# A change to a kernel

A Trainium2 kernel in Tile. Each change is traced through the code before it is run; then its result is given, and at the end why.

## The inputs

From the reference program:

~~~python
D_MODEL = 1024
BATCH = 1
SEQ = 256
DEPTH = 2
DEC_BATCH = 1
DEC_SEQ = 1024
PAST_LEN = 512
GRID_W = 64
N_MIXERS = 2
N_S5_LAYERS = (DEPTH + 1) // 2
N_ATTN_LAYERS = DEPTH // 2
GROUP_CH = 16
N_GROUPS = D_MODEL // GROUP_CH
STATE_DIM = 64
DT_MIN = 0.001
DT_MAX = 0.1
HEAD_DIM = 128
N_HEADS = D_MODEL // HEAD_DIM
N_KV_HEADS = 2
KV_REP = N_HEADS // N_KV_HEADS
D_Q = N_HEADS * HEAD_DIM
D_KV = N_KV_HEADS * HEAD_DIM
QKV_DIM = D_Q + 2 * D_KV
Q_BLOCK = 128
ROPE_THETA = 10000.0
AXIS_PAIRS = HEAD_DIM // 4
ATTN_SCALE = HEAD_DIM ** -0.5
D_FF = -(-8 * D_MODEL // (3 * 256)) * 256
DEEPNORM_ALPHA = (2.0 * DEPTH) ** 0.25
DEEPNORM_BETA = (8.0 * DEPTH) ** -0.25
LN_EPS = 1e-6
RMS_EPS = 1e-6
kernel_name = "hybrid_s5_gqa_prefix_diffusion_step"
~~~

The reference program's inputs, by name, type and shape:

~~~text
x_prompt: float32 [1, 256, 1024]
x_sample: float32 [1, 1024, 1024]
c: float32 [1, 1024]
cache_k: float32 [1, 1, 512, 2, 128]
cache_v: float32 [1, 1, 512, 2, 128]
state_s5: float32 [1, 1, 2, 2, 64, 64]
c_ctx: float32 [1024]
w_mod: float32 [2, 1024, 6144]
b_mod: float32 [2, 6144]
ln_g: float32 [2, 2, 1024]
ln_b: float32 [2, 2, 1024]
w_s5_in: float32 [1, 1024, 1024]
s5_a_re: float32 [1, 2, 64, 64]
s5_a_im: float32 [1, 2, 64, 64]
s5_log_dt: float32 [1, 2, 64]
s5_b_re: float32 [1, 2, 64, 64, 16]
s5_b_im: float32 [1, 2, 64, 64, 16]
s5_c_re: float32 [1, 2, 64, 16, 64]
s5_c_im: float32 [1, 2, 64, 16, 64]
s5_d: float32 [1, 1024]
w_s5_glu: float32 [1, 1024, 2048]
w_s5_out: float32 [1, 1024, 1024]
w_qkv: float32 [1, 1024, 1536]
q_norm_g: float32 [1, 128]
k_norm_g: float32 [1, 128]
w_o: float32 [1, 1024, 1024]
w_ffn_in: float32 [2, 1024, 5632]
w_ffn_out: float32 [2, 2816, 1024]
~~~

## The kernel

This version passes the check below. Parts that the changes do not touch are left out, as marked.

~~~python
import math
from contextlib import ExitStack
import concourse.bass as bass
import concourse.tile as tile
from concourse import mybir
F32 = mybir.dt.float32
F32R = mybir.dt.float32r
I32 = mybir.dt.int32
AF = mybir.ActivationFunctionType
ALU = mybir.AluOpType
AX = mybir.AxisListType
P = 128
D = 1024
KT = 8
# ... lines 15 to 19 left out
NF = FF // P
NG = 64
# ... lines 22 to 24 left out
class Kernel:
    def __init__(self, tc, I, O):
        self.tc, self.nc, self.I, self.O = tc, tc.nc, I, O
# ... lines 28 to 31 left out
    def page(self, dt=F32, shape=(P, 512)):
        return self.pages.tile(list(shape), dt, tag="pg", name=self.nm("pg"))
    def fm(self, dt, chunks=(0, 1, 2), x=None):
        x = x or [[None] * 3 for _ in range(KT)]
        for kt in range(KT):
# ... lines 37 to 44 left out
        return self.pages.tile([P, 256], dt, tag="hp", bufs=self.NHALF, name=self.nm("hp"))
# ... lines 46 to 61 left out
        return p.tile([P, 1024], F32, tag="wr", bufs=2 - (p is not self.wpools[0]), name=self.nm("wr"))
# ... lines 63 to 102 left out
        self.nc.vector.tensor_tensor(lo, src, hi.bitcast(F32), op=ALU.subtract)
    def consts(self):
        nc, I = self.nc, self.I
# ... lines 106 to 148 left out
    def gemv_fin(self, l, b, tp, vector=False):
        nc = self.nc
        m = self.mods[:, l, 4 * b:4 * b + 4, :]
        bias = self.bmod[:, l, 4 * b:4 * b + 4, None].to_broadcast([P, 4, 2])
# ... lines 153 to 163 left out
class S5(Kernel):
    def s5_load_poles(self):
        I = self.I
# ... lines 167 to 171 left out
        I, pr, po, ld = self.I, self.prm, self.prmo, self.nc.sync.dma_start
# ... lines 173 to 180 left out
    def s5_params(self):
# ... lines 182 to 207 left out
        are, aim = self.pa[:, 0, :], self.pa[:, 1, :]
# ... lines 209 to 223 left out
        h, h2 = tl("h"), tl("h2")
        v.tensor_scalar(h, r, 0.5, None, op0=ALU.mult)
        v.tensor_tensor(h2, h, h, op=ALU.mult)
# ... lines 227 to 368 left out
    def s5_u_load(self, pool, fb, both, bufs=3):
        nc = self.nc
        U = pool.tile([P, 8, 194], F32, tag="U", bufs=bufs, name=self.nm("U"))
# ... lines 372 to 380 left out
    def s5_in_table(self, u):
# ... lines 382 to 389 left out
        for ri in range(2):
# ... lines 391 to 393 left out
            for o, p, q, op in ((m1, a, x1, ALU.mult), (m2, b, x2, ALU.mult), (t[:, :, ri], m1, m2, ALU.add)):
                nc.vector.tensor_tensor(o, p, q, op=op)
                yield 0.6
        return t
    def s5_bb(self, k):
        x = self.psum((P, 16, 2, 16))
        self.nc.scalar.activation(x, self.BB[:, 16 * k:16 * k + 16], AF.Copy)
# ... lines 401 to 411 left out
    def s5_in_trans(self, t):
        nc = self.nc
        tin = self.inpool.tile([P, 8, P], F32, tag="tin", bufs=3, name=self.nm("tin"))
        for h in range(2):
# ... lines 416 to 419 left out
            nc.scalar.activation(tin[:, 4 * h:4 * h + 4, :].rearrange("p a b -> p (a b)"), ps, AF.Copy)
        return tin
    def s5_in(self, u, tin, U):
        nc = self.nc
        for k in range(4):
            ps = self.psum()
            g = 4 * (u % 2) + k
            for ri in range(2):
                w = tin[:, 2 * k + ri, :]
                o = ps[:, 161 * ri:161 * ri + 161]
                nc.tensor.matmul(o[0:64], w[:, 0:64], U[:, g, 33:194], start=True, stop=True, tile_position=(0, 0))
                nc.tensor.matmul(o[64:128], w[:, 64:128], U[:, g, 160::-1], start=True, stop=True,
                                 tile_position=(0, 64))
            nc.scalar.activation(self.X[u // 8][:, 4 * (u % 8) + k, :, 1:162],
                                 ps[:, 0:322].rearrange("p (r c) -> p r c", r=2), AF.Copy)
    def s5_scan(self, hf):
        v = self.nc.vector
        X = self.X[hf]
        H = NG // 2
        sm = self.sm[:, H * hf:H * hf + H]
        for s in range(128):
            m = 2 if s < 32 else 1
            cols = lambda r, o=0: X[:, :, r, s + o:s + o + 129 * (m - 1) + 1:129]
            al, t = slice(None), 0.07 + m * H / 960
            nxt = cols(al, 1)
            w = self.stmp.tile([P, 8 * H], F32, tag=f"sw{hf}", name=self.nm("sw"))[:, :4 * H * m]
            if self.dense:
                w = w.rearrange("p (g k r m) -> p g k r m", g=H, k=2, r=2)
                shp = [P, H, 2, 2, m]
                v.tensor_tensor(w, cols(al)[:, :, :, None, :].to_broadcast(shp),
                                sm[:, :, :, :, None].to_broadcast(shp), op=ALU.mult)
                yield t + 3 * m * H / 960
                a, b = w[:, :, 0], w[:, :, 1]
                v.tensor_tensor(a, a, nxt, op=ALU.add)
                yield t + m * H / 960
                v.tensor_tensor(nxt, a, b, op=ALU.add)
                yield t + m * H / 960
            else:
# ... lines 458 to 460 left out
                v.tensor_tensor(w[:, 0], cols(slice(None, None, -1)), f[:, :, 2:0:-1][:, :, :, None].to_broadcast(shp), op=ALU.mult)
                yield t + m * H / 960
                v.tensor_tensor(w[:, 1], cols(al), f[:, :, 0:4:3][:, :, :, None].to_broadcast(shp), op=ALU.mult)
                yield t + m * H / 960
                v.tensor_tensor(w[:, 0], w[:, 0], nxt, op=ALU.add)
                yield t + m * H / 960
                v.tensor_tensor(nxt, w[:, 0], w[:, 1], op=ALU.add)
                yield t + m * H / 960
    def s5_out_load(self, fb):
        nc = self.nc
        g0 = 8 * fb
        U = self.s5_u_load(self.upool, fb, False, 4)
# ... lines 473 to 477 left out
        else:
            tt = [self.gpool.tile([P, 2, 2, 128], F32, tag="gw", name=self.nm("tt")) for _ in range(4)]
            for i in range(4):
                nc.sync.dma_start(tt[i], src[:, 2 * i:2 * i + 2])
        G = self.upool.tile([P, 8, 128], F32, tag="G", bufs=4, name=self.nm("G"))
        for i in range(8):
            nc.sync.dma_start(G[16 * i:16 * i + 16],
                              self.dPF[g0:g0 + 8].rearrange("g c t h -> c g (t h)")[:, :, 16 * (7 - i):16 * (7 - i) + 128])
        return U, tt, G
    def s5_states(self, fb, vector):
        nc = self.nc
        X = self.X[fb // 4]
# ... lines 490 to 493 left out
        else:
            nc.scalar.activation(S[0:64], X[0:64, gs, :, 0:161], AF.Copy)
        nc.scalar.activation(S[64:128, :, :, 0:128], X[64:128, gs, :, 127::-1], AF.Copy)
        nc.scalar.activation(S[64:128, :, :, 128:161], X[64:128, gs, :, 161:128:-1], AF.Copy)
        return S
    def s5_out(self, fb, loaded, S):
        nc = self.nc
        U, tt, G = loaded
        Z = self.upool.tile([P, 8, 161], F32, tag="Z", bufs=2, name=self.nm("Z"))
        for a, n in ((0, 3), (3, 3), (6, 2)):
            ps = self.psum()
            for k in range(n):
                o = ps[:, 161 * k:161 * k + 161]
                nc.tensor.matmul(o, G[:, a + k, :], U[:, a + k, 33:194], start=True, stop=False)
                for ri in range(2):
                    nc.tensor.matmul(o, tt[(a + k) // 2][:, (a + k) % 2, ri, :], S[:, a + k, ri, :], start=False, stop=(ri == 1))
            nc.scalar.activation(Z[:, a:a + n, :].rearrange("p a b -> p (a b)"), ps[:, 0:161 * n], AF.Gelu_apprx_tanh)
        nc.gpsimd.dma_start(self.dZL[fb].rearrange("(p g) c -> p g c", g=8), Z[:, :, 0:128])
        nc.gpsimd.dma_start(self.dZC[fb].rearrange("(p g) c -> p g c", g=8), Z[:, :, 129:161])
YW = (2.5, 3, 1, 4, 3.5, 1, 1.6)
class Dense(S5):
    def gemm(self, w, rh, rl, c):
        ps = self.psum()[:, :CH[c][1]]
        for kt in range(KT):
            self.mm3([ps], w[0](P * kt), w[1](P * kt), rh[kt][c:c + 1], rl[kt][c:c + 1], kt == 0, kt == KT - 1)
        return ps
    def gemm_all(self, w, rh, rl):
        ps = [self.psum()[:, :n] for _, n in CH]
        for kt in range(KT):
            self.mm3(ps, w[0](P * kt), w[1](P * kt), rh[kt], rl[kt], kt == 0, kt == KT - 1)
        return ps
    def accumulate(self, acc, gate, f, c, ps):
        cd = int(c == 2)
        self.nc.vector.scalar_tensor_tensor(acc[f][c], ps, gate[:, f, cd:cd + 1], acc[f][c],
                                            op0=ALU.mult, op1=ALU.add)
    def ln_cols(self, l, w, nl, sh, sc):
        cp, v = self.cp, self.nc.vector
        g, b = self.lng[:, l, w, :], self.lnb[:, l, w, :]
        if sc is None:
            return None, None, g, b
        A = cp.tile([P, KT, 2], F32, name=self.nm("A"))
        B = cp.tile([P, KT, 2], F32, name=self.nm("B"))
# ... lines 536 to 538 left out
        v.tensor_tensor(A, t, bc(g), op=ALU.mult)
        v.tensor_tensor(B, t, bc(b), op=ALU.mult)
        v.tensor_tensor(B, B, self.mod(nl, sh), op=ALU.add)
# ... lines 542 to 545 left out
        return A, B, ga, ba
    def rsqrt(self, out, x, scale, eps):
# ... lines 548 to 552 left out
        if n > 4:
            w = self.page()
            k = iter(range(0, 5 * n, n))
            sm = lambda: w[:, (o := next(k)):o + n]
# ... lines 557 to 559 left out
        xv, u, t, i, y = (fit(sm()) for _ in range(5))
        v.tensor_scalar(xv, x, scale, eps, op0=ALU.mult, op1=ALU.add)
        v.tensor_scalar(i.bitcast(I32), xv.bitcast(I32), 1, None, op0=ALU.logical_shift_right)
        v.tensor_scalar(u, xv, -0.5, None, op0=ALU.mult)
        v.tensor_scalar(y.bitcast(I32), i.bitcast(I32), -1.0, float(0x5f3759df), op0=ALU.mult, op1=ALU.add)
        for it in range(3):
# ... lines 566 to 572 stand in the diff
        n = CH[c][1]
        nt = n // P
        cd = int(c == 2)
        def spread(col):
            ps = self.psum()[:, :n]
            for t in range(nt):
# ... lines 579 to 581 left out
        mm(pm, self.ones, self.rs.pop(c), start=True, stop=True)
        q = {}
        for kt in range(KT):
            v.tensor_tensor(acc[kt][c], acc[kt][c], pm, op=ALU.subtract)
            q[kt] = self.pgn(n)
            nc.scalar.activation(q[kt], acc[kt][c], AF.Square)
            if kt > 2:
                v.tensor_tensor(q[0], q[0], q.pop(kt - 2), op=ALU.add)
            if kt in (2, 5):
                yield YW[1] * n / 512
        for kt in range(KT - 2, KT):
            v.tensor_tensor(q[0], q[0], q.pop(kt), op=ALU.add)
        yield YW[2] * n / 512 + YW[3]
# ... lines 595 to 599 left out
        yield YW[4]
        pr = spread(rstd)
        for kt in range(KT):
            a = acc[kt][c]
            v.tensor_tensor(a, a, pr, op=ALU.mult)
            if A is not None:
                if c < 2:
                    t = self.page()
                elif kt % 2 == 0:
                    pair = self.page(F32, (P, 2, 256))
# ... lines 610 to 633 stand in the diff
        else:
# ... lines 635 to 641 stand in the diff
        def step():
            t = next(gens[0], None)
# ... lines 644 to 650 stand in the diff
                while gens and clock[0] >= clock[1]:
                    clock[1] = max(clock[1], clock[0] - 2.0) + step()
        for units, cs in zip(outs, passes):
            run(units)
            if not gens:
                clock[1] = clock[0] + YW[0]
            gens += [ln(c, ready) for c in cs]
        for c, units in heads or ():
            while not ready[c]:
                clock[1] = clock[0] + step()
            run(units)
        lap = 0
        while gens:
            for g in [gens[-1]] * (2 if lap == 3 else 1) + gens[-2::-1]:
                if next(g, 0) == 0:
# ... lines 666 to 676 stand in the diff
        self.xr = raw
        self.hs = {}
        self.X = {n: [None] * 4 for n in ("B11", "B21", "B22", "T1", "T2", "T3", "T4")}
        self.xt = {}
        self.xq = {"B11": 0, "B21": 0, "B22": 0, "T1": 0, "T2": 0, "T3": 0, "T4": 0, "C": 0}
    def h_split(self, kt, c, eng):
        if c < 2:
            hi, lo = self.page(F32R), self.page(F32R)
        else:
            p = self.page(F32R, (P, 2, 256))
            hi, lo = p[:, 0, :], p[:, 1, :]
        self.nc.scalar.activation(hi, self.xr[kt][c], AF.Copy)
        eng.tensor_tensor(lo, self.xr[kt][c], hi.bitcast(F32), op=ALU.subtract)
# ... lines 690 to 706 stand in the diff
            x, y = {"T1": lambda: (r[k][1], r[k][0]), "T2": lambda: (r[k + 4][1], self.xt["T1", k]),
                    "T3": lambda: (r[k + 4][1], r[k][1]), "T4": lambda: (r[k + 4][0], self.xt["T2", k])}[n]()
            v.tensor_tensor(t, x, y, op=ALU.subtract)
# ... lines 710 to 733 stand in the diff
            self.iraw[self.il] = r
            self.il += 1
    def i_step(self):
        nc = self.nc
        v = nc.vector
        n = len(self.items)
        a, b, c = self.ik, self.ik - 1, self.ik - 2
        self.ik += 1
        if a < n:
# ... lines 743 to 749 stand in the diff
            else:
                t = self.page()
                x, y, op = {"S1": ("A21", "A22", ALU.add), "S2": ("S1", "A11", ALU.subtract),
                            "S3": ("A11", "A21", ALU.subtract), "S4": ("A12", "S2", ALU.subtract)}[name]
                x, y = (A[z] if z in A else self.isum[i, z] for z in (x, y))
                v.tensor_tensor(t, x, y, op=op)
            self.isum[i, name] = t
        if 0 <= b < n:
            i, name = self.items[b]
            hi = self.ihi[i, name] = self.page(F32R)
            nc.scalar.activation(hi, self.isum[i, name], AF.Copy)
        if 0 <= c < n:
            i, name = self.items[c]
            hi, lo = self.ihi.pop((i, name)), self.page(F32R)
            v.tensor_tensor(lo, self.isum[i, name], hi.bitcast(F32), op=ALU.subtract)
            self.isp[i, name] = (hi, lo)
            if c + 1 == n or self.items[c + 1][0] > i:
                self.iraw.pop(i)
                if self.il < i + 3:
                    self.i_load()
    def i_until(self, k):
        while self.ik - 2 < min(k, len(self.items)):
            self.i_step()
    def spill(self, t, c, x):
        o, n = CH[c]
        self.nc.sync.dma_start(self.dI[t][:, o:o + n], x)
    def ffn_step(self, i, kind, act):
        nc = self.nc
# ... lines 778 to 783 stand in the diff
            self.i_until(self.iu + AHEAD)
        W = [self.isp[i, o] for o in ops]
        def product(bank, first):
            (wh, wl), X = W[0], self.X[PROD[kind][1]]
            if first:
                e[bank] = self.psum()
            for k in range(4):
                xh, xl = X[k]
                o = slice(P * k, P * k + P)
                for j, (p, q) in enumerate(((wh, xh), (wh, xl), (wl, xh))):
                    mm(e[bank], p[:, o], q, start=(first and k == 0 and j == 0), stop=(k == 3 and j == 2), skip_group_check=True)
            return e[bank]
        def ctx():
            ps = self.psum()[:, :256]
            for k in range(KT):
                wh, wl = W[k // 4]
                o = slice(P * (k % 4), P * (k % 4) + P)
                xh, xl = self.hs[k, 2]
                for j, (p, q) in enumerate(((wh, xh), (wh, xl), (wl, xh))):
                    mm(ps, p[:, o], q, start=(k == 0 and j == 0), stop=(k == KT - 1 and j == 2))
# ... lines 804 to 835 stand in the diff
            self.spill(t, 1, x)
        elif kind == "G":
            ps = ctx()
            e["g"] = self.half()
            ac(e["g"], ps, act)
        else:
            ps = ctx()
# ... lines 843 to 862 stand in the diff
        self.X = self.hs = self.xr = self.xt = self.ev = None
    def out_plan(self, wout, nk, n):
        return [w[:, o:min(o + 1024, P * nk)] for _ in range(n) for w in wout for o in range(0, P * nk, 1024)]
    def spilled(self, c, i):
        o, n = CH[c]
# ... lines 868 to 873 left out
    def out_start(self, nk, passes, raw):
        self.zraw = raw
        self.zo = [(c, i) for cs in passes for i in range(nk) for c in cs]
        self.zr, self.zs, self.zl, self.zk = {}, {}, 0, 0
    def z_ahead(self, k, load=None):
        n = len(self.zo)
        while self.zl < min(n, k + (ZL if load is None else load)):
            self.zr[self.zl] = self.zraw(*self.zo[self.zl])
            self.zl += 1
        while self.zk < min(n, k):
            c, i = self.zo[self.zk]
            if c < 2:
                hi, lo = self.page(F32R), self.page(F32R)
            else:
                p = self.page(F32R, (P, 2, 256))
                hi, lo = p[:, 0, :], p[:, 1, :]
            self.split(hi, lo, self.zr.pop(self.zk))
            self.zs[c, i] = hi, lo
            self.zk += 1
    def out_chunks(self, acc, gate, nk, passes, residual, scale=None, hook=()):
# ... lines 894 to 897 left out
        def load(c, f):
            acc[f][c] = self.pgn(CH[c][1])
            residual(acc[f][c], f, c)
        def unit(p, f, lo):
            cs = passes[p]
# ... lines 903 to 911 left out
            base = sum(nk * len(x) for x in passes[:p])
            for i in range(lo, hi):
# ... lines 914 to 918 left out
                if f == 7:
                    for c in cs:
                        self.zs.pop((c, i))
                    if p + 1 < len(passes):
                        if i >= 2:
                            self.z_ahead(base + nk * len(cs) + min((i - 1) * len(passes[p + 1]), ZE))
                    else:
                        while hook and len(hook) > nh * (nk - 1 - i) / nk:
                            hook.pop(0)()
            if hi == nk:
                for c, ps in zip(cs, st["ps"]):
                    if scale:
                        self.nc.scalar.activation(acc[f][c], acc[f][c], AF.Copy, scale=scale)
                    self.accumulate(acc, gate, f, c, ps)
                    if f == 1:
                        rs = self.rs[c] = self.pgn(CH[c][1])
                        g.tensor_tensor(rs, acc[0][c], acc[1][c], op=ALU.add)
                    if f > 1:
                        (v if f == 7 else g).tensor_tensor(self.rs[c], self.rs[c], acc[f][c], op=ALU.add)
            return 3 * (hi - lo) * sum(CH[c][1] for c in cs) / 2220
        return [[lambda p=p, f=f, o=o: unit(p, f, o) for f in range(8) for o in range(0, nk, 8)] for p in range(len(passes))]
# ... lines 940 to 943 left out
class Attn(Ffn):
    def at_consts(self):
        nc, cp = self.nc, self.cp
        self.E = self.apool.tile([P, 8, 32], F32R, name="E")
        e = self.page()[:, :256].rearrange("p (h c) -> p h c", c=32)
# ... lines 949 to 955 left out
        for c in range(2):
            a, b = self.page(), self.page()
            nc.sync.dma_start(a, self.I["rope"][0][:, 512 * c:512 * c + 512])
            nc.sync.dma_start(b, self.I["rope"][1][:, 512 * c:512 * c + 512])
            self.cos.append(a)
            self.sin.append(b)
    def at_rope(self, x, c, v=None):
        v = v or self.nc.vector
        s = self.page()
# ... lines 965 to 968 left out
    def at_evac(self, ps, c, gain, h, S):
# ... lines 970 to 972 left out
        hi, lo = self.pgn(n, F32R), self.pgn(n, F32R)
        nc.scalar.activation(x, ps, AF.Copy, scale=self.gains[:, gain:gain + 1])
        nc.scalar.activation(q, ps, AF.Square)
        nc.scalar.activation(hi, q, AF.Copy)
        nc.gpsimd.tensor_tensor(lo, q, hi.bitcast(F32), op=ALU.subtract)
# ... lines 978 to 985 left out
        self.later.append(rows)
# ... lines 987 to 998 left out
    def at_head(self, hh, hl):
# ... lines 1000 to 1002 left out
        self.Sk = [self.pgn(n)[0:32] for _, n in CH]
# ... lines 1004 to 1018 left out
        def val(t):
# ... lines 1020 to 1029 left out
            vv = self.page(F32R, (P, 2, 256))
            if t >= 8:
                f = self.half()
                nc.scalar.activation(f, ps, AF.Copy)
# ... lines 1034 to 1042 left out
        self.last = []
# ... lines 1044 to 1092 left out
    def at_cache(self):
        nc = self.nc
        for g in range(2):
            x = self.page()
            nc.sync.dma_start(x, self.I["cache_k"][g])
            hi, lo = self.page(F32R), self.page(F32R)
            self.split(hi, lo, x)
            self.KH[g, 3] = (hi, lo)
        for t in range(4):
            x = self.half()
            nc.sync.dma_start(x, self.I["cache_v"][t])
            vv = self.page(F32R, (P, 2, 256))
            self.split(vv[:, 0, :], vv[:, 1, :], x)
            self.VH[10 + t] = vv
    def at_qload(self, h):
        self.qr = [self.pgn(n) for _, n in CH]
        for x, (o, n) in zip(self.qr, CH):
            self.nc.sync.dma_start(x, self.dQ[h][:, o:o + n])
    def at_qsplit(self, h, c):
        n = CH[c][1]
        hi, lo = self.pgn(n, F32R), self.pgn(n, F32R)
        self.nc.scalar.activation(hi, self.qr[c], AF.Copy)
        self.nc.gpsimd.tensor_tensor(lo, self.qr[c], hi.bitcast(F32), op=ALU.subtract)
# ... lines 1116 to 1141 left out
    def at_exp(self, u, qt, kc):
# ... lines 1143 to 1149 left out
        nc.scalar.activation(p, u["bank"].pop((qt, kc)), AF.Exp, bias=nb[:, 0:1], scale=rq, accum_out=sm[:, kc:kc + 1])
# ... lines 1151 to 1161 left out
    def at_trans(self, u, i):
# ... lines 1163 to 1169 left out
        hi, lo = self.page(F32R, (P, 2, 256)), self.page(F32R, (P, 2, 256))
        self.split(hi, lo, pt)
        u["pt"][i] = (hi, lo)
    def at_pv(self, u, i):
# ... lines 1174 to 1178 left out
        hi, lo = u["pt"].pop(i)
        mm = nc.tensor.matmul
        last = u["ns"] - 1
        for a in range(2):
# ... lines 1183 to 1187 left out
            mm(o, vl, hi[:, a, :], start=False, stop=(i == last and a == 1))
        if i == last:
# ... lines 1190 to 1194 left out
            nc.scalar.activation(bs, b, AF.Copy)
# ... lines 1196 to 1198 left out
    def attention(self, ahead):
        units = [dict(h=h, pair=pr, nk=3 if pr < 4 else 1, ns=6 if pr < 4 else 1, p={}, pt={}, st={}, bank={})
                 for h in range(8) for pr in range(5)]
        self.ao = []
        S = [(u, qt, kc) for u in units for qt in range(2) for kc in range(u["nk"])]
        TT = [(u, i) for u in units for i in range(u["ns"])]
        X, V = list(S), list(TT)
# ... lines 1206 to 1208 left out
        while V:
            if step == AS[0]:
                self.at_later()
            if step in AS[1:4]:
                self.last.pop(0)()
            if step == AS[4]:
                self.at_scale(6, 8)
            if TT:
                u, i = TT[0]
                kc = (2 * i) // 4
                if all(emX.get(key(u, qt, kc), step) < step - LG[0] for qt in range(2)):
                    self.at_trans(u, i)
                    emT[key(u, i)] = step
                    TT.pop(0)
            if S:
                u, qt, kc = S.pop(0)
# ... lines 1225 to 1231 left out
            if X:
                u, qt, kc = X[0]
                if emS.get(key(u, qt, u["nk"] - 1), step) < step:
                    self.at_exp(u, qt, kc)
                    emX[key(u, qt, kc)] = step
                    X.pop(0)
# ... lines 1238 to 1240 left out
            if emT.get(key(u, i), step) < step - LG[1]:
                V.pop(0)
                if u["h"] == 7:
                    for f in ahead.pop((u["pair"], i), ()):
# ... lines 1245 to 1248 left out
            step += 1
        self.qq = None
    def ao_new(self):
        h = len(self.ao)
        if h % 2 == 0:
            self.ao_c = self.page(F32, (P, 2, 256))
# ... lines 1255 to 1261 stand in the diff
        with ExitStack() as st:
            st.enter_context(tc.manual_schedule())
            dp = st.enter_context(tc.tile_pool(name="dram", bufs=1, space=bass.MemoryType.DRAM))
            self.dT = dp.tile([8, P, 8, 2, 8, 16], F32, name="dT")
            self.dPF = dp.tile([NG, 16, 15, 16], F32, name="dPF")
# ... lines 1267 to 1270 left out
            self.cp = st.enter_context(tc.tile_pool(name="cp", bufs=1))
            self.small = st.enter_context(tc.tile_pool(name="small", bufs=2))
            self.NHALF, self.NPAGE = NHP
# ... lines 1274 to 1278 left out
            self.wpools, self.nr = [tc.alloc_tile_pool(name="w", bufs=2, side="left")], 0
            self.mixer0()
            self.pages = tc.alloc_tile_pool(name="pages", bufs=self.NPAGE, side="right", reuse_waits="tile")
            self.rest()
# ... lines 1283 to 1288 left out
    def rest(self):
        tc, nc, I = self.tc, self.nc, self.I
        L = self.rows
        new = lambda: [[None] * 3 for _ in range(KT)]
        TWO, ONE = ((0, 2), (1,)), ((0,), (1,), (2,))
        def keep(eng, kt, c):
            o, n = CH[c]
            eng.dma_start(self.dX[kt][:, o:o + n], acc[kt][c])
        def store(eng, kt, c):
            o, n = CH[c]
            eng.dma_start(self.O["y"][kt][:, o:o + n], acc[kt][c])
        def last(s):
# ... lines 1301 to 1304 left out
        ready = [False] * 3
        def some(c, names, k=1):
            def f():
                if ready[c]:
                    for n in names:
                        if self.x_next(n):
                            return
            return [f] * k
        self.wpools.append(tc.alloc_tile_pool(name="w2", bufs=1, side="left", reuse_waits="tile"))
        zz = new()
        def zload(c):
            for kt in range(KT):
                if c < 2:
                    z = self.page()
                elif kt % 2 == 0:
                    pair = self.page(F32, (P, 2, 256))
                if c == 2:
                    z = pair[:, kt % 2, :]
                src = self.dZL[kt].rearrange("(j q) c -> q j c", j=8)[:, 4 * c:4 * c + 4] if c < 2 else \
                    self.dZC[kt].rearrange("(j q) c -> q j c", j=8)
# ... lines 1325 to 1355 stand in the diff
        acc = new()
        self.x_start(new())
        hooks = [lambda k=k: self.w_ahead(0.5 * k + 0.5) for k in range(8)]
        outs = self.out_chunks(acc, self.mod(0, 5), NF, TWO, self.residual, None,
                               some(0, ("B11", "B21"), 8) + hooks + some(2, ("C",), 8))
        self.wseq += L("w_qk")[:2] + L("w_v") + L("w_qk")[2:]
        hh, hl = new(), new()
        def heads():
            self.at_consts()
            h = self.at_head(hh, hl)
            def take(c):
                for kt in range(KT):
                    if (kt, c) not in self.hs:
                        self.h_split(kt, c, (nc.vector, nc.gpsimd)[kt % 2])
                    hh[kt][c], hl[kt][c] = self.hs[kt, c]
            for c in (0, 2, 1):
                yield c, [lambda: take(c)] + h[c]
        self.cross(outs, TWO, acc, self.ln_cols(0, 1, 1, 0, 1), self.xr, ready, heads(), keep)
        acc = None
# ... lines 1375 to 1379 left out
        self.out_start(KT, TWO, lambda c, h: self.ao[h][c])
# ... lines 1381 to 1383 left out
        self.apool.release()
        acc = new()
        hook = ffn_hook(1)
        outs = self.out_chunks(acc, self.mod(1, 2), KT, TWO, self.residual, None, hook)
        ffn(1, self.ln_cols(1, 0, 1, 3, 4), outs, acc, ONE)
# ... lines 1389 to 1397 stand in the diff
        self.prm = tc.alloc_tile_pool(name="prm", bufs=1, side="left")
        self.ttmp = tc.alloc_tile_pool(name="ttmp", bufs=1, side="left")
        self.prmo = tc.alloc_tile_pool(name="prmo", bufs=1, side="left")
        self.ptmp = tc.alloc_tile_pool(name="ptmp", bufs=24, side="left")
        self.pages = tc.alloc_tile_pool(name="pgA", bufs=48, side="right", reuse_waits="tile")
# ... lines 1403 to 1413 left out
        for kt in range(4):
# ... lines 1415 to 1418 left out
        for kt in range(5, KT):
            xload(kt)
        self.s5_load()
        s1 = self.cp.tile([P, KT, 2], F32, name="s1")
        b1 = self.mod(0, 0)
        hh, hl = [[None] * 3 for _ in range(KT)], [[None] * 3 for _ in range(KT)]
        p2 = {}
        def modulate(kts):
            lag = None
            for kt in kts:
                x = xl.pop(kt)
                for c, (o, n) in enumerate(CH):
                    if c == 2 and kt % 2:
                        hh[kt][2], hl[kt][2] = p2.pop(kt - 1)
                    elif c == 2:
                        a, b = self.page(F32R, (P, 2, 256)), self.page(F32R, (P, 2, 256))
                        hh[kt][2], hl[kt][2] = a[:, 0, :], b[:, 0, :]
                        p2[kt] = a[:, 1, :], b[:, 1, :]
                    else:
                        hh[kt][c], hl[kt][c] = self.page(F32R), self.page(F32R)
                    cd = int(c == 2)
                    xc = x[:, o:o + n]
                    nc.vector.tensor_scalar(xc, xc, s1[:, kt, cd:cd + 1], b1[:, kt, cd:cd + 1], op0=ALU.mult, op1=ALU.add)
                    if lag:
                        lag()
                    nc.scalar.activation(hh[kt][c], xc, AF.Copy)
                    lag = lambda h=hh[kt][c], l=hl[kt][c], xc=xc: nc.vector.tensor_tensor(
                        l, xc, h.bitcast(F32), op=ALU.subtract)
            lag()
        def first(kts, fs=(0, 1)):
# ... lines 1449 to 1451 left out
        def evac(f, ps):
            ut = xp.tile([P, T], F32, tag="x", name=self.nm("ut"))
            for c, (o, n) in enumerate(CH):
                nc.scalar.activation(ut[:, o:o + n], ps[c], AF.Copy)
            self.s5_u_store(f, ut)
        def some(gen, k):
            for _ in range(k):
                next(gen, None)
        prm = self.s5_params()
        some(prm, 2)
        self.gemv(0, 0, g0)
        some(prm, 1)
# ... lines 1464 to 1467 left out
        nc.vector.tensor_scalar(s1[:, 0:4], self.mod(0, 1)[:, 0:4], 1.0, None, op0=ALU.add)
        ps = [[self.psum()[:, :n] for _, n in CH] for _ in range(2)]
        modulate(range(4))
        some(prm, 1)
        first([0])
        sa = self.gemv_mm(g1)
        first([1])
        self.gemv_fin(0, 1, self.gemv_tr(sa), True)
        first([2])
        sb = self.gemv_mm(g3)
        first([3], [0])
        self.gemv_fin(0, 3, self.gemv_tr(sb), True)
        first([3], [1])
        nc.vector.tensor_scalar(s1[:, 4:8], self.mod(0, 1)[:, 4:8], 1.0, None, op0=ALU.add)
        modulate(range(4, KT))
        first(range(4, KT))
        some(prm, 2)
        self.LS = 0
        self.w_ahead(1)
        some(prm, 9)
# ... lines 1488 to 1497 left out
        def kernel():
            if nk[1] < nk[0]:
                self.s5_kernel(nk[1], to.pop(nk[1]))
# ... lines 1501 to 1504 left out
        def inputs():
            for u in range(18):
                if u < 16 and u not in self.PU:
                    ti[u] = yield from self.s5_in_table(u)
                if 0 < u < 17:
                    tin[u - 1] = self.s5_in_trans(ti.pop(u - 1))
# ... lines 1511 to 1513 left out
        def one(u):
            self.nin += 1
            self.s5_in(u, tin.pop(u), U[u // 2])
            if u % 2 and u // 2 + 2 < 8:
                U.append(self.s5_u_load(self.inpool, u // 2 + 2, True, 2))
        self.LS = 0
        for f in range(2, 8):
            w = self.w_next()
            ps = [self.psum()[:, :n] for _, n in CH]
            for kt in range(KT):
# ... lines 1524 to 1529 left out
                if f == 7 and kt == 0:
# ... lines 1531 to 1533 left out
                    self.inpool = tc.alloc_tile_pool(name="ui", bufs=2, side="left", reuse_waits="tile")
                    U = [self.s5_u_load(self.inpool, f, True, 2) for f in range(2)]
                    h0 = self.inpool.tile([P, NG, 2], F32, tag="h0", bufs=1, name="h0")
                    nc.sync.dma_start(h0, I["state"])
                    gin = inputs()
                if f == 7 and kt > 1:
                    some(gin, 1 if kt < 4 else 2)
# ... lines 1541 to 1545 left out
        for i in range(2):
            nc.gpsimd.tensor_copy(self.X[i][:, :, :, 0], h0[:, 32 * i:32 * i + 32])
# ... lines 1548 to 1550 left out
        def gemv_step():
            k = gk[0]
            gk[0] += 1
            if k < 20:
                sm[k] = self.gemv_mm(g.pop(0))
                if k < 19:
                    g.append(self.gemv_load(*todo[k + 1]))
            if 0 <= k - 1 < 20:
                tp[k - 1] = self.gemv_tr(sm.pop(k - 1))
            if 0 <= k - 2 < 20:
                self.gemv_fin(*todo[k - 2], tp.pop(k - 2))
# ... lines 1562 to 1593 left out
        self.upool = tc.alloc_tile_pool(name="uo", bufs=2, side="left", reuse_waits="tile")
# ... lines 1595 to 1632 left out
def prep(inp):
    H={}
    f32=np.float32
    C=np.ascontiguousarray
# ... lines 1637 to 1717 left out
    I = {k: nc.dram_tensor("in_" + k, a.shape, mybir.dt.from_np(a.dtype), kind="ExternalInput").ap()
         for k, a in arrays.items()}
# ... lines 1720 to 1724 left out
~~~

## The check

Each version is built for the chip and then run in the instruction-level simulator with its race detector on. The run must end, and the outputs must be finite and agree with the reference within bounds. A version can fail by a data race, a semaphore race, a deadlock, NaN or inf, wrong values, a read of memory that it has not written, or a refusal by the build. The simulator fills memory that was never written with NaN and refuses most reads of bytes that still belong to an earlier tile. Tile gives a tile its slot at its first write; tiles of one tag take their slots in the order in which the code first writes them, while other ready work may be reordered; a deadlock over slots is found when the kernel is built.

## Change 1, to the kernel above

~~~diff
--- before.py
+++ after.py
@@ -566,7 +566,7 @@
             v.tensor_tensor(t, y, y, op=ALU.mult)
             v.tensor_tensor(t, t, u, op=ALU.mult)
             v.scalar_tensor_tensor(out if it == 2 else y, t, 1.5, y, op0=ALU.add, op1=ALU.mult)
-    def layer_norm(self, acc, c, cols, raw, ready, after=None):
+    def layer_norm(self, acc, c, cols, raw, ready, after=None, then=()):
         nc = self.nc
         v, mm = nc.vector, nc.tensor.matmul
         A, B, ga, ba = cols
@@ -610,24 +610,24 @@
                 if c == 2:
                     t = pair[:, kt % 2, :]
                 raw[kt][c] = t
-                if kt % 2:
-                    v.tensor_scalar(t, a, A[:, kt, cd:cd + 1], B[:, kt, cd:cd + 1], op0=ALU.mult, op1=ALU.add)
-                else:
-                    nc.scalar.activation(t, a, AF.Identity, bias=B[:, kt, cd:cd + 1], scale=A[:, kt, cd:cd + 1])
+                nc.scalar.activation(t, a, AF.Identity, bias=B[:, kt, cd:cd + 1], scale=A[:, kt, cd:cd + 1])
             else:
                 self.affine(acc, cols, kt, c, after)
             if kt % 2:
                 yield YW[5] * n / 512
         ready[c] = True
         if A is not None:
+            then = iter(then)
             for kt in range(KT):
                 self.affine(acc, cols, kt, c, after)
-                if kt % 2:
-                    yield YW[6] * n / 512
+                t = next(then, 0.0) + next(then, 0.0)
+                if kt % 2 or t:
+                    yield t or YW[6] * n / 512
+            yield from then
     def affine(self, acc, cols, kt, c, after):
         nc = self.nc
         _, _, ga, ba = cols
-        if kt % 2 if cols[0] is not None else c == 2 and kt in (1, 3, 5):
+        if cols[0] is None and c == 2 and kt in (1, 3, 5):
             nc.gpsimd.tensor_scalar(acc[kt][c], acc[kt][c], ga[:, kt:kt + 1], ba[:, kt:kt + 1],
                                     op0=ALU.mult, op1=ALU.add)
             after(nc.gpsimd, kt, c)
@@ -635,7 +635,7 @@
             nc.scalar.activation(acc[kt][c], acc[kt][c], AF.Identity, bias=ba[:, kt:kt + 1],
                                  scale=ga[:, kt:kt + 1])
             after(nc.scalar, kt, c)
-    def boundary(self, outs, passes, ln, heads, ready):
+    def boundary(self, outs, passes, ln, heads, ready, slow=1.0):
         gens = []
         self.rs = {}
         clock = [0.0, 0.0]
@@ -644,7 +644,7 @@
             if t is None:
                 gens.pop(0)
                 t = YW[0]
-            return t
+            return t * slow
         def run(units):
             for u in units:
                 clock[0] += u() or 0.0
@@ -666,11 +666,14 @@
                     gens.remove(g)
             lap += 1
 PROD = {"P1": ("A11", "B11"), "P2": ("A12", "B21"), "P3": ("S4", "B22"), "P4": ("A22", "T4"), "P5": ("S1", "T1"),
-        "P6": ("S2", "T2"), "P7": ("S3", "T3"), "Z3": ("S4", "B22")}
+        "P6": ("S2", "T2"), "P7": ("S3", "T3")}
 FULL = ("A11", "S1", "S2", "A12", "S3", "A22", "S4", "A21"), ("P1", "P5", "P6", "P2", "P7", "G", "P4", "P3", "U")
 HEAD = ("A11", "A12", "A21", "A22"), ("P1", "P2", "G", "U")
-TAIL = ("S1", "S2", "S3", "S4", "A22"), ("P6", "P5", "P7", "Z3", "P4")
-AHEAD = 4
+TAIL = ("S1", "S2", "S3", "A22", "S4"), ("P6", "P5", "P7", "P4", "P3")
+HEAD0 = ("A11", "A12"), ("P1", "P2")
+TAIL0 = ("S1", "S2", "S3", "A11", "A12", "A22", "S4", "A21"), ("P6", "P5", "P7", "G", "P4", "P3", "U")
+AHEAD = 5
+YT, YS = 1.8, 1.4
 ZL, ZS, ZE = 3, 2, 12
 class Ffn(Dense):
     def x_start(self, raw):
@@ -690,17 +693,16 @@
         self.hs[kt, c] = hi, lo
     def x_next(self, n):
         nc, r = self.nc, self.xr
-        v, g = nc.vector, nc.gpsimd
+        v = nc.vector
         k = self.xq[n]
         if k == (8 if n == "C" else 4):
             return False
         self.xq[n] += 1
-        eng = (v, g)[k % 2]
         if n == "C":
-            self.h_split(k, 2, eng)
+            self.h_split(k, 2, v)
         elif n[0] == "B":
             kt, c = k + 4 * (n[1] == "2"), int(n[2]) - 1
-            self.h_split(kt, c, eng)
+            self.h_split(kt, c, v)
             self.X[n][k] = self.hs[kt, c]
         else:
             t = self.page()
@@ -710,24 +712,31 @@
             self.xt[n, k] = t
             hi, lo = self.page(F32R), self.page(F32R)
             nc.scalar.activation(hi, t, AF.Copy)
-            eng.tensor_tensor(lo, t, hi.bitcast(F32), op=ALU.subtract)
+            v.tensor_tensor(lo, t, hi.bitcast(F32), op=ALU.subtract)
             self.X[n][k] = hi, lo
         return True
     def x_all(self, *names):
         for n in names:
             while self.x_next(n):
                 pass
+    def x_rest(self, *names):
+        for n in names or ("T1", "T2", "T3", "T4", "B22"):
+            while self.x_next(n):
+                yield YT
     def i_start(self, win, pairs, first):
         self.win = win
         p = list(pairs)
-        self.segs = [(t, HEAD) for t in p[:first]] + [(t, TAIL) for t in p[:first]] + [(t, FULL) for t in p[first:]]
+        a, b = first[0], sum(first)
+        self.nhead = b
+        self.segs = [(t, HEAD0 if t < a else HEAD) for t in p[:b]] + [(t, TAIL0 if t < a else TAIL) for t in p[:b]] + \
+                    [(t, FULL) for t in p[b:]]
         self.items = [(i, n) for i, (_, (names, _)) in enumerate(self.segs) for n in names]
         self.iraw, self.isum, self.ihi, self.isp, self.il, self.ik, self.iu = {}, {}, {}, {}, 0, 0, 0
         self.ev = {}
     def i_load(self):
         if self.il < len(self.segs):
             r = []
-            for h in range(2):
+            for h in range(1 if self.segs[self.il][1] is HEAD0 else 2):
                 x = self.w_raw()
                 self.nc.sync.dma_start(x, self.win[2 * self.segs[self.il][0] + h])
                 r.append(x)
@@ -743,7 +752,7 @@
             i, name = self.items[a]
             while self.il <= i:
                 self.i_load()
-            g, u = self.iraw[i]
+            g, u = (self.iraw[i] * 2)[:2]
             A = {"A11": g[:, :512], "A12": g[:, 512:], "A21": u[:, :512], "A22": u[:, 512:]}
             if name[0] == "A":
                 t = A[name]
@@ -778,6 +787,8 @@
         v, mm, ac = nc.vector, nc.tensor.matmul, nc.scalar.activation
         t = self.segs[i][0]
         e = self.ev.setdefault(t, {})
+        head, tail = (self.segs[i][1] in z for z in ((HEAD, HEAD0), (TAIL, TAIL0)))
+        self.x_all(*{"T2": ("T1", "T2"), "T4": ("T1", "T2", "T4")}.get(PROD.get(kind, (0, "C"))[1], (PROD.get(kind, (0, "C"))[1],)))
         ops = {"G": ("A11", "A12"), "U": ("A21", "A22")}.get(kind) or (PROD[kind][0],)
         while any((i, o) not in self.isp or self.items.index((i, o)) >= self.iu for o in ops):
             self.iu += 1
@@ -804,32 +815,43 @@
             return ps
         if kind == "P1":
             R = product("R", True)
-            e["s1"] = self.page()
-            ac(e["s1"], R, AF.Copy)
+            e["s2" if head else "s1"] = x = self.page()
+            ac(x, R, AF.Copy)
         elif kind == "P2":
             B = product("B", True)
-            v.tensor_tensor(e["s1"], e["s1"], B, op=ALU.add)
-            ac(e["s1"], e["s1"], act)
+            x = e["s1"] = self.page() if head else e["s1"]
+            v.tensor_tensor(x, e["s2"] if head else x, B, op=ALU.add)
+            ac(x, x, act)
         elif kind == "P5":
             product("Q", True)
         elif kind == "P6":
-            R = product("R", False)
+            R = product("R", tail)
+            if tail:
+                e["p1"] = e["s2"]
             e["s2"] = self.page()
-            ac(e["s2"], R, AF.Copy)
+            if tail:
+                v.tensor_tensor(e["s2"], e["p1"], R, op=ALU.add)
+            else:
+                ac(e["s2"], R, AF.Copy)
         elif kind == "P7":
             R = product("R", False)
             x = e["t22"] = self.page()
-            v.tensor_copy(x, e["Q"])
+            if tail:
+                v.tensor_tensor(x, e["p1"], e["Q"], op=ALU.add)
+            else:
+                v.tensor_copy(x, e["Q"])
             v.tensor_tensor(x, x, R, op=ALU.add)
         elif kind == "P4":
             R = product("R", False)
+            if tail:
+                x = e.pop("p1")
+                v.tensor_tensor(x, x, R, op=ALU.add)
+                R = x
             v.tensor_tensor(e["s1"], e["s1"], R, op=ALU.mult)
             self.spill(t, 0, e["s1"])
-        elif kind in ("P3", "Z3"):
+        elif kind == "P3":
             x = e["s2"]
-            if kind == "Z3":
-                v.tensor_tensor(x, x, e["Q"], op=ALU.add)
-            Q = product("Q" if kind == "P3" else "Z", kind == "Z3")
+            Q = product("Q", False)
             v.tensor_tensor(x, x, Q, op=ALU.add)
             ac(x, x, act)
             v.tensor_tensor(x, x, e["t22"], op=ALU.mult)
@@ -843,20 +865,14 @@
             v.tensor_tensor(e["g"], e["g"], ps, op=ALU.mult)
             self.spill(t, 2, e["g"])
         return 5.9 / 2 if kind in "GU" else 2.75
-    def ffn_heads(self, act, first):
-        U = []
-        for i in range(first):
-            for kind in HEAD[1]:
-                U.append((kind, lambda i=i, kind=kind: self.ffn_step(i, kind, act)))
-        h0 = [lambda: self.x_all("B11", "B21")] + [u for k, u in U[:2]]
-        h2 = [lambda: self.x_all("C")] + [u for k, u in U[2:]]
-        return [(0, h0), (2, h2)]
-    def ffn_body(self, act, first, last):
-        ready = {0: ("T1", "T2"), 1: ("T3",), 2: ("B22",), 3: ("T4",)}
-        for i in range(first, len(self.segs)):
+    def ffn_heads(self, act):
+        U = [(kind, lambda i=i, kind=kind: self.ffn_step(i, kind, act))
+             for i in range(self.nhead) for kind in self.segs[i][1][1]]
+        k = next((k for k, (kind, _) in enumerate(U) if kind in "GU"), len(U))
+        return [(0, [u for _, u in U[:k]]), (2, [u for _, u in U[k:]])]
+    def ffn_body(self, act, last):
+        for i in range(self.nhead, len(self.segs)):
             for s, kind in enumerate(self.segs[i][1][1]):
-                if i == first:
-                    self.x_all(*ready.get(s, ()))
                 if i == len(self.segs) - 1:
                     last(s)
                 self.ffn_step(i, kind, act)
@@ -1255,7 +1271,7 @@
         self.ao.append([self.page(), self.page(), self.ao_c[:, h % 2, :]])
 SC = (6.3, 6, 2, 8, 20, 25.0, (9, 11, 13, 15))
 NHP = 13, 88
-GF, FF1 = 2, 3
+GF, FF1 = (6, 0), (2, 4)
 class Full(Attn):
     def run(self):
         tc, nc, I = self.tc, self.nc, self.I
@@ -1325,31 +1341,35 @@
                 nc.sync.dma_start(z.rearrange("p (j c) -> p j c", j=4 if c < 2 else 8), src)
                 zz[kt][c] = z
         self.x_start(zz)
-        for c in (0, 2, 1):
+        for c in (0, 1, 2):
             zload(c)
-        heads = self.ffn_heads(AF.Sigmoid, GF)
-        for c, units in heads:
+        self.x_all("B11", "B21")
+        rest, k = self.x_rest("T1", "T2", "T3", "T4", "B22", "C"), 0
+        for c, units in self.ffn_heads(AF.Sigmoid):
             for u in units:
                 u()
+                k += 1
+                for _ in range(2 if k > 2 else 0):
+                    next(rest, None)
         self.out_start(KT, TWO, self.spilled)
         self.wseq += self.out_plan(L("w_s5_out"), KT, 2)
         self.LS = 1.5
-        self.ffn_body(AF.Sigmoid, GF, last)
+        self.ffn_body(AF.Sigmoid, last)
         acc = new()
         def inputs(x, f, c):
             o, n = CH[c]
             nc.sync.dma_start(x, I["x"][f][:, o:o + n])
         def ffn(l, cols, outs, acc, passes):
             raw = self.xr
-            self.cross(outs, TWO, acc, cols, raw, ready, self.ffn_heads(AF.Silu, FF1), keep)
+            self.cross(outs, TWO, acc, cols, raw, ready, self.ffn_heads(AF.Silu), keep, self.x_rest())
             self.out_start(NF, passes, self.spilled)
             self.wseq += self.out_plan(L("w_ffn_out", l), NF, len(passes))
             self.LS = 1.5
-            self.ffn_body(AF.Silu, FF1, last)
+            self.ffn_body(AF.Silu, last)
         def ffn_hook(l):
             self.x_start(new())
             self.i_start(L("w_ffn_in", l), range(NF), FF1)
-            return some(0, ("B11", "B21"), 8) + [lambda k=k: self.i_until(k) for k in range(4)] + some(2, ("C",), 8)
+            return some(0, ("B11", "B21"), 8) + [lambda k=k: self.i_until(k) for k in range(6)] + some(2, ("C",), 8)
         outs = lambda: self.out_chunks(acc, self.mod(0, 2), KT, TWO, inputs, ALPHA, ffn_hook(0))
         ffn(0, self.ln_cols(0, 0, 0, 3, 4), outs(), acc, TWO)
         self.apool = tc.alloc_tile_pool(name="ap", bufs=1, side="left", reuse_waits="tile")
@@ -1389,9 +1409,10 @@
         acc = new()
         outs = self.out_chunks(acc, self.mod(1, 5), NF, ONE, self.residual)
         self.cross(outs, ONE, acc, self.ln_cols(1, 1, None, None, None), None, ready, None, store)
-    def cross(self, outs, passes, acc, cols, raw, ready, heads, after):
+    def cross(self, outs, passes, acc, cols, raw, ready, heads, after, then=()):
         ready[:] = [False] * 3
-        self.boundary(outs, passes, lambda c, ready: self.layer_norm(acc, c, cols, raw, ready, after), heads, ready)
+        self.boundary(outs, passes, lambda c, ready: self.layer_norm(acc, c, cols, raw, ready, after, then if c == 1 else ()),
+                      heads, ready, YS if then else 1.0)
     def mixer0(self):
         tc, nc, I = self.tc, self.nc, self.I
         self.gpool = tc.alloc_tile_pool(name="gp", bufs=8, side="left")
~~~

### Trace

1. Hunks, in order.
 - `layer_norm` gains `then`; the raw copy goes wholly to ScalarE; `then` steps run between affines.
 - `affine` leaves GpSimd except at c == 2 of the last norm.
 - `boundary` gains `slow`, which scales only a clock.
 - `PROD` loses Z3; HEAD0/TAIL0 are added; AHEAD goes from 4 to 5.
 - `x_next` uses VectorE only; `x_rest` is new.
 - `i_start` takes a pair; `i_load` may load one half.
 - `ffn_step` calls `x_all` itself and keeps P1 in `e["s2"]`, a "pg" page, instead of an open bank.
 - `ffn_heads`, `ffn_body`, `GF, FF1`, `rest` and `cross` follow.

2. Does the algebra still hold? T1=B12-B11, T2=B22-T1, T3=B22-B12, T4=B21-T2. The head gives s2 = P1 and s1 = act(P1+P2). In the tail, P6 opens R with `product("R", tail)`, so R=P6, p1=P1 and s2=P1+P6. P5 opens Q. P7 makes R=P6+P7 and t22=p1+Q+R=P1+P5+P6+P7, the second-chunk up value. P4 makes p1+R=P1+P6+P7+P4, the first-chunk up value. P3 makes s2+Q=P1+P6+P5+P3, the second-chunk gate. All four match the FULL path. `x = e.pop("p1")` comes after P7's last use of it.

3. Are accumulation flags and operands legal? The first matmul of a bank carries `start=(first and k == 0 and j == 0)`. For tail P6 `first` is true and the bank is fresh. P7 and P4 continue R; P3 continues Q, opened by P5. Each VectorE sum reads at most one PSUM operand: `e["p1"], e["Q"]` first, then `x, R`. The Trainium skill's PSUM page allows one tensor input from PSUM, so this closes.

4. Names before first use. HEAD0 loads one half; `(self.iraw[i] * 2)[:2]` makes u an alias of g, and only A11 and A12 are named there. TAIL0 loads both halves. In `x_all`, kind G has no PROD entry, so the default gives "C". T2 brings T1 first; T4 brings T1 and T2. In `layer_norm`, `then` runs only for c == 1, after `raw[kt][1]` is complete for all kt. The pass order puts c = 0 and 2 first, so T1 and T4 find their c = 0 operands. `next(then, 0.0)` on an exhausted generator returns 0.0. `yield t or YW[6] * n / 512` never yields zero, so the `== 0` test of the final lap is not met early.

5. ScalarE in place of GpSimd: the affine has the same per-partition A, B, ga and ba, and `after(nc.scalar, ...)` is the existing branch. Nothing here changes a value beyond rounding.

6. Page slots. Can the first FFN-like pass hold its live pages in NPAGE = 88? `GF = (6, 0)`, so there are six HEAD0 segments and 12 units. After unit 3 each unit draws two from `rest`: k = 3..12 is ten times two, 20 steps. T1, T2, T3, T4 and B22 are 4 steps each, exactly 20. C is therefore not split in the heads.

7. Live pages at the first G, in TAIL0 of t = 0, after P6, P5 and P7:
 - X pages: B11, B21, B22 and T1..T4, seven of 8 pages, 56. The FULL segments use all of these later.
 - Raw c = 2: four pair pages, unread so far.
 - Heads: s1 and s2 for six t, 12. P6 adds a new s2 while p1 lives, and P7 adds t22: 14.
 - Raw c = 0 and 1 and the T temporaries are past their last reader.
 Sum: 74.

8. Weight pages at that point. Head items are 0..11; the tail is 12 S1, 13 S2, 14 S3, 15 A11, 16 A12, 17 A22, 18 S4, 19 A21, then 20 S1 and 21 S2 of the next tail. P7 needs 14, so iu = 15 and `i_until(20)`. `while self.ik - 2 < ...` leaves splits done through 19, `ihi` through 20 and `isum` through 21. Items 12..14 are consumed. Live: 15..19 at two pages, 10; one hi for 20; isum pages for 20 and 21. That is 13, and the total is 87.

9. G begins with `self.x_all(...)` on C. `h_split(0, 2)` takes one page: 88, full. Raw pair 0 is freed only after kt = 1 has been read as well. `h_split(1, 2)` asks for an 89th page. What could free one? The A11 and A12 splits wait for G, and G needs every C split. A22 waits for P4 and then for U, which both stand behind G in TensorE's order. p1 and s1 wait for P4's VectorE work, coded after the C splits. S1 and S2 of the next tail wait for later steps. In per-engine code order this is a closed cycle.

10. Is there an escape? Were P4's matmuls and its VectorE work moved ahead of G and the C splits, p1's page would come free: T4, A22 and R are ready. The pass runs under `tc.manual_schedule()`, whose body is not shown, and other ready work may be reordered in general. So it is left open here whether the cycle is certain on every schedule. The excess is one page, so it hangs on that freedom.

11. Comparison with the former plan: two heads held s1 only, C was split in the heads, and AHEAD was 4. FULL at G then needs 64 + 3 + 15 = 82. With AHEAD 5, FULL rises to about 84, which fits. The six-head tail is the new peak.

12. Later passes with `FF1 = (2, 4)`: the HEAD segments include G, so C is split early. In a TAIL0 the sum is 64 + 12 + 2 plus about 17 of weights, over 88, yet there the blocked writes are lookahead splits. G's operands already exist, and TensorE can proceed and free four pages. That one resolves itself. The c = 1 norm with `then` also runs close to 88, but the unseen unit lines decide its exact overlap.

13. Weighing: values, flags and operand legality close. What remains open is the slot cycle at C in the first tail, one page over the pool, met when the build assigns slots. The forecast is a deadlock found at build, with a real chance that reordering lets P4 go first and the version passes.

Verdict before the run: it deadlocks (chance of passing: 46 in 100).

### Result

The version deadlocked.

~~~text
DeadlockException: Deadlock detected!
Tile wr_1198_5219 (needed by I-5220, InstDMACopy from kernel.py::741) is waiting for a slot of tag 'wr' of pool 'w' (bufs=2); all of that tag's slots are held by wr_1128_4988, wr_1197_5217.
Tile pg_1201_5239 (needed by I-5240, InstActivation from kernel.py::691) is waiting for a slot of tag 'pg' of pool 'pages' (bufs=88); all of that tag's slots are held by pg_1038_4735, pg_1039_4738, pg_1040_4741, pg_1041_4744, pg_1042_4747, pg_1043_4748, pg_1044_4751, pg_1045_4752, pg_1046_4755, pg_1047_4756, pg_1048_4759, pg_1049_4760, pg_1050_4763, pg_1051_4764, pg_1052_4767, pg_1053_4768, pg_1054_4771, pg_1055_4772, pg_1056_4775, pg_1057_4776, pg_1076_4826, pg_1080_4845, pg_1085_4867, pg_1087_4871, pg_1088_4872, pg_1090_4877, pg_1091_4878, pg_1095_4898, pg_1097_4903, pg_1098_4904, pg_1100_49 [cut]
If the tiles on a line above must be live at the same time, raise bufs= for their tag or give some of them another tag.
  line 1742, in kernel: with tile.TileContext(nc) as tc:
~~~

## Trying a fix

Step 9 of the trace: line 691, the activation in `h_split`, wants `pg_1201`, the 89th page, with bufs=88. Held are `pg_1038` to `pg_1041`, the unsplit c = 2 pairs. `GF = (6, 0)` set this off; fewer heads release pages and defer `T4` and `B22`.

~~~diff
--- before.py
+++ after.py
@@ -1272,5 +1272,5 @@
 SC = (6.3, 6, 2, 8, 20, 25.0, (9, 11, 13, 15))
 NHP = 13, 88
-GF, FF1 = (6, 0), (2, 4)
+GF, FF1 = (4, 0), (2, 4)
 class Full(Attn):
     def run(self):
~~~

Four heads draw 12 steps, so T1 to T3 are split and T4 and B22 wait for their products. At the first C split the operands and raws take at most 61 pages, head results 10 and weights 13: 84. The later peak is about 87, with spills delayed. In the second tail one lookahead page may wait for G's matmuls, which are ready. The main risk is `FF1 = (2, 4)`, where six heads pass 88 and rely on TensorE running ahead. Chance of passing: 70 in 100.

The patched version deadlocked.

~~~text
DeadlockException: Deadlock detected!
Tile wr_1864_8642 (needed by I-8643, InstDMACopy from kernel.py::741) is waiting for a slot of tag 'wr' of pool 'w' (bufs=2); all of that tag's slots are held by wr_1739_8160, wr_1767_8303.
Tile pg_1857_8606 (needed by I-8607, InstTensorTensor from kernel.py::773) is waiting for a slot of tag 'pg' of pool 'pages' (bufs=88); all of that tag's slots are held by pg_1622_7658, pg_1623_7659, pg_1624_7662, pg_1625_7663, pg_1626_7666, pg_1627_7667, pg_1628_7673, pg_1629_7674, pg_1630_7677, pg_1631_7678, pg_1632_7681, pg_1633_7682, pg_1634_7688, pg_1635_7689, pg_1636_7692, pg_1637_7693, pg_1658_7769, pg_1662_7792, pg_1668_7820, pg_1672_7839, pg_1680_7870, pg_1687_7901, pg_1702_7963, pg_1703_7966, pg_1704_7969, pg_1705_7972, pg_1706_7975, pg_1707_7978, pg_1708_7981, pg_1709_7984, pg_1722_ [cut]
[cut]
~~~

### A second try, on top of the first

The first fault is gone: allocation got past the first pass, and another fault that it hid now shows. The message, cut after `pg_1722_`, names `pg_1857` for the `lo` of `i_step` at line 773. Among its holders, `pg_1622` to `pg_1637` fit B11 and B21, `pg_1702` to `pg_1709` fit C, and the six singles before C fit s1 and s2 of the first three heads. `FF1 = (2, 4)` carries two such pages for each of six heads, 12. All operands and C take 64 and the lookahead about 12, so 88 before any extra split. TensorE likely stands at a matmul that waits for VectorE work behind that blocked `lo`, so it cannot free pages. A repair must make the peak fit without that help: three heads hold six.

~~~diff
--- before.py
+++ after.py
@@ -1272,5 +1272,5 @@
 SC = (6.3, 6, 2, 8, 20, 25.0, (9, 11, 13, 15))
 NHP = 13, 88
-GF, FF1 = (4, 0), (2, 4)
+GF, FF1 = (4, 0), (2, 1)
 class Full(Attn):
     def run(self):
~~~

Head results fall from 12 pages to six, so after the heads 64 + 6 + 12 = 82 pages leave room for the remaining splits. While units run, lookahead near 17 gives about 87. In the tail the count can touch 89 for a moment, after the norm is drained and with G's operands ready. Values stay the same, as the tail handles both head kinds. The risk is the overlap with norm temporaries, whose lines are partly left out, and later passes not yet reached. Chance of passing: 70 in 100.

The patched version passed the check.

The run confirms that four heads in the first pass and three in the later ones fit the pool; it was not run on a chip. It does not confirm the second try's guess about a norm matmul, which rests on left-out lines. "A repair must make the peak fit without that help" is false: a TAIL0 G still counts 64 + 8 + 17 = 89 and passes. The patch cures the fault and gives up two early heads in the first pass and three in each later one.

## Why change 1 failed

The message and the code give the rule for the first pass: 88 slots must cover all pages live together, except those whose last reader can run without the blocked write. G needs every C split, so nothing it holds up can free a page. Before the change a head kept only s1, C was split in the heads, and `AHEAD` was 4.

The second fault breaks the same rule in a later pass. Six heads keep 12 result pages; with 64 operand pages and 12 of lookahead the pool is exactly full once the heads are done, and further lookahead goes over it. A lookahead write that waits is harmless only while the last reader of some held page can run without it; here that means TensorE, which must go on and release operands. The run shows that it could not; which wait held it is not settled by the printed lines. With three heads the sum is 82.

On a chip. The build stops while the instructions are being ordered, so no program exists and nothing reaches a chip.

The trace in hindsight. Steps 7 to 9 decided the first result: 74 + 13 = 87, the first C split 88, the second blocked.

False details:
- Step 10, "The excess is one page", and step 13, "one page over the pool": that is only the first block. C takes eight pages and gives back a raw pair at every second split, so the last split would need 87 + 8 - 3 = 92, four over. p1's page alone would not have been enough.
- Step 12, "That one resolves itself": a later pass with `FF1 = (2, 4)` deadlocked once the first pass fitted. Whether it stopped in the heads or in a TAIL0 is not settled.

Step 10 left open whether P4 could overtake G under `manual_schedule`, an unseen body; the result settles that it did not. The 17 of step 12 is the count at G after G's own lookahead. At that point the patched version counts 64 + 6 + 2 + 17 = 89, one over, and it passed, so a nominal excess of one lookahead page does not by itself deadlock.

To carry over. When a change holds more partial results or lookahead tiles in one shared tag, count the live pages in every pass at each step that allocates more, and ask whether each page's last reader stands behind that very step. Do not trust an excess to resolve itself until the engine that frees the pages is shown to be free to run.
